# HGRN output stage: per-head sums of squares moved from a VectorE reduction to ScalarE accumulator outputs, with the matching semaphore changes

A Trainium2 kernel in raw Bass, reviewed for correctness before it was run.

## The reference

~~~python
import jax, jax.numpy as jnp
from jax import lax
import numpy as np
D_MODEL = 1024
BATCH = 1
SEQ = 2048
DEPTH = 1
CHUNK = 64
QBLOCK = 128
EPS = 1e-6
D_MIX_A = D_MODEL
HGRN_EXPAND = 128
HGRN_HEADS = D_MIX_A // HGRN_EXPAND
HGRN_DK = HGRN_EXPAND
HGRN_DV = D_MIX_A // HGRN_HEADS
D_MIX_B = D_MODEL
SB_HEAD_DIM = 64
SB_HEADS = D_MIX_B // SB_HEAD_DIM
D_MIX = D_MIX_A + D_MIX_B
IN_WIDTHS = (HGRN_HEADS * HGRN_DK, HGRN_HEADS * HGRN_DK, D_MIX_A, D_MIX_A,
             D_MIX_B, D_MIX_B, D_MIX_B, D_MIX_B)
D_IN = sum(IN_WIDTHS)
IN_OFFSETS = tuple(int(v) for v in np.cumsum(IN_WIDTHS)[:-1])
kernel_name = "hybrid_hgrn2_stickbreaking_adaln_trunk"
def rms_norm(x, g):
    xf = x.astype(jnp.float32)
    y = xf * lax.rsqrt(jnp.mean(xf * xf, axis=-1, keepdims=True) + EPS)
    return (y * g.astype(jnp.float32)).astype(x.dtype)
def hgrn2_mixer(q, f_logit, i, lb):
    bsz, seq = q.shape[0], q.shape[1]
    n_chunks = seq // CHUNK
    q = jax.nn.silu(q.astype(jnp.float32))
    fl = f_logit.astype(jnp.float32)
    lb = lb.astype(jnp.float32)
    log_f = jnp.logaddexp(jnp.log(lb), jnp.log1p(-lb) + jax.nn.log_sigmoid(fl))
    k = (1.0 - lb) * jax.nn.sigmoid(-fl)
    def to_chunks(t, d):
        return t.reshape(bsz, n_chunks, CHUNK, HGRN_HEADS, d).transpose(1, 0, 3, 2, 4)
    qc = to_chunks(q, HGRN_DK)
    kc = to_chunks(k, HGRN_DK)
    ic = to_chunks(i.astype(jnp.float32), HGRN_DV)
    bc = jnp.cumsum(to_chunks(log_f, HGRN_DK), axis=3)
    causal = jnp.tril(jnp.ones((CHUNK, CHUNK), dtype=bool))[:, :, None]
    def step(state, xs):
        q_, k_, i_, b_ = xs
        diff = b_[:, :, :, None, :] - b_[:, :, None, :, :]
        decay = jnp.where(causal, jnp.exp(jnp.where(causal, diff, 0.0)), 0.0)
        scores = jnp.einsum('bhtd,bhsd,bhtsd->bhts', q_, k_, decay)
        b_last = b_[:, :, -1, :]
        o = (jnp.einsum('bhts,bhsv->bhtv', scores, i_)
             + jnp.einsum('bhtd,bhdv->bhtv', q_ * jnp.exp(b_), state))
        k_dec = k_ * jnp.exp(b_last[:, :, None, :] - b_)
        state = jnp.exp(b_last)[..., None] * state + jnp.einsum('bhsd,bhsv->bhdv', k_dec, i_)
        return state, o
    s0 = jnp.zeros((bsz, HGRN_HEADS, HGRN_DK, HGRN_DV), jnp.float32)
    _, o = lax.scan(step, s0, (qc, kc, ic, bc))
    return o.transpose(1, 0, 3, 2, 4).reshape(bsz, seq, HGRN_HEADS, HGRN_DV)
def stick_breaking_attention(q, k, v):
    seq = q.shape[1]
    scale = SB_HEAD_DIM ** -0.5
    qh = q.astype(jnp.float32).transpose(0, 2, 1, 3)
    kh = k.astype(jnp.float32).transpose(0, 2, 1, 3)
    vh = v.astype(jnp.float32).transpose(0, 2, 1, 3)
    outs = []
    for nb in range(seq // QBLOCK):
        t0, t1 = nb * QBLOCK, (nb + 1) * QBLOCK
        z = jnp.einsum('bhtd,bhsd->bhts', qh[:, :, t0:t1], kh[:, :, :t1]) * scale
        mask = jnp.arange(t1)[None, :] < (t0 + jnp.arange(QBLOCK))[:, None]
        log_keep = jnp.where(mask, jax.nn.log_sigmoid(-z), 0.0)
        rc = lax.cumsum(log_keep, axis=3, reverse=True)
        after = jnp.concatenate([rc[..., 1:], jnp.zeros_like(rc[..., :1])], axis=-1)
        w = jnp.where(mask, jnp.exp(jax.nn.log_sigmoid(z) + after), 0.0)
        outs.append(jnp.einsum('bhts,bhsd->bhtd', w, vh[:, :, :t1]))
    o = jnp.concatenate(outs, axis=2)
    return o.transpose(0, 2, 1, 3)
def setup_inputs(seed: int = 0) -> dict:
    key = jax.random.key(seed)
    ks = jax.random.split(key, 12)
    f32 = jnp.float32
    x = jax.random.normal(ks[0], (BATCH, SEQ, D_MODEL), f32)
    c = jax.random.normal(ks[1], (BATCH, D_MODEL), f32)
    w_ada = jax.random.normal(ks[2], (DEPTH, D_MODEL, 3 * D_MODEL), f32) * (0.5 * D_MODEL ** -0.5)
    b_ada = jax.random.normal(ks[3], (DEPTH, 3 * D_MODEL), f32) * 0.01
    norm_g = 1.0 + 0.01 * jax.random.normal(ks[4], (DEPTH, D_MODEL), f32)
    w_in = jax.random.normal(ks[5], (DEPTH, D_MODEL, D_IN), f32) * D_MODEL ** -0.5
    lb_logits = jax.random.normal(ks[6], (DEPTH, HGRN_HEADS * HGRN_DK), f32)
    hgrn_norm_g = 1.0 + 0.01 * jax.random.normal(ks[7], (DEPTH, HGRN_DV), f32)
    sb_norm_g = 1.0 + 0.01 * jax.random.normal(ks[8], (DEPTH, SB_HEAD_DIM), f32)
    w_out = jax.random.normal(ks[9], (DEPTH, D_MIX, D_MODEL), f32) * D_MIX ** -0.5
    final_g = 1.0 + 0.01 * jax.random.normal(ks[10], (D_MODEL,), f32)
    return {"x": x, "c": c, "w_ada": w_ada, "b_ada": b_ada, "norm_g": norm_g,
            "w_in": w_in, "lb_logits": lb_logits, "hgrn_norm_g": hgrn_norm_g,
            "sb_norm_g": sb_norm_g, "w_out": w_out, "final_g": final_g}
def reference(x, c, w_ada, b_ada, norm_g, w_in, lb_logits, hgrn_norm_g, sb_norm_g, w_out, final_g):
    bsz, seq = x.shape[0], x.shape[1]
    lb_cum = jnp.cumsum(jax.nn.softmax(lb_logits.astype(jnp.float32), axis=0), axis=0)
    lower_bounds = lb_cum - lb_cum[0:1]
    c_act = jax.nn.silu(c)
    for layer in range(DEPTH):
        mod = c_act @ w_ada[layer] + b_ada[layer]
        shift, scale, gate = jnp.split(mod, 3, axis=-1)
        h = rms_norm(x, norm_g[layer]) * (1.0 + scale[:, None, :]) + shift[:, None, :]
        u = h @ w_in[layer]
        a_q, a_f, a_i, a_g, b_q, b_k, b_v, b_g = jnp.split(u, IN_OFFSETS, axis=-1)
        o_a = hgrn2_mixer(a_q, a_f, a_i, lower_bounds[layer])
        o_a = rms_norm(o_a, hgrn_norm_g[layer]).reshape(bsz, seq, D_MIX_A)
        o_a = (o_a * jax.nn.silu(a_g.astype(jnp.float32))).astype(x.dtype)
        o_b = stick_breaking_attention(b_q.reshape(bsz, seq, SB_HEADS, SB_HEAD_DIM),
                                       b_k.reshape(bsz, seq, SB_HEADS, SB_HEAD_DIM),
                                       b_v.reshape(bsz, seq, SB_HEADS, SB_HEAD_DIM))
        o_b = rms_norm(o_b, sb_norm_g[layer]).reshape(bsz, seq, D_MIX_B)
        o_b = (o_b * jax.nn.silu(b_g.astype(jnp.float32))).astype(x.dtype)
        y = jnp.concatenate([o_a, o_b], axis=-1) @ w_out[layer]
        x = x + gate[:, None, :] * y
    return rms_norm(x, final_g)
_drawn_inputs = setup_inputs
def setup_inputs(seed=0):
    import zlib
    import numpy as np
    out = dict(_drawn_inputs(seed))
    spreads = {}
    factors = {'b_ada': 7.178, 'norm_g': 8.0, 'hgrn_norm_g': 8.0, 'sb_norm_g': 8.0, 'final_g': 5.845}
    for name, (base, spread) in spreads.items():
        noise = np.random.default_rng([zlib.crc32(name.encode()), seed]).standard_normal(out[name].shape)
        drawn = base * np.exp(spread * noise) if base else spread * noise
        out[name] = __import__('jax').numpy.asarray(drawn.astype(out[name].dtype))
    for name, factor in factors.items():
        out[name] = (out[name] * factor).astype(out[name].dtype)
    return out
~~~

## The kernel before

This version passed the check below.

Parts that the change does not touch are left out, as marked.

~~~python
from contextlib import ExitStack
import concourse.bass as bass
from concourse import mybir
F32 = mybir.dt.float32
F32R = mybir.dt.float32r
I32 = mybir.dt.int32
BF16 = mybir.dt.bfloat16
ALU = mybir.AluOpType
ACT = mybir.ActivationFunctionType
AX = mybir.AxisListType
P = 128
D = 1024
SEQ = 2048
KD = D // P
TB = SEQ // P
TG = SEQ // 512
EPS = 1e-6
GH = 8
GD = 128
SH = 16
SD = 64
NHEAD = GH + SH
WC = 256
NCH = 8 * D // WC
CH_T = D // WC
KO = 2 * D // P
KH = KD // 2
NP7 = 7
HALF = SEQ // 2
NLEV = 8
NPRED = 6
class Mem:
    def __init__(self, nc, stack):
        self.nc, self.stack = nc, stack
    def sb(self, name, shape, dt=F32):
        return self.stack.enter_context(self.nc.sbuf_tensor(name, shape, dt))
    def ps(self, name, shape):
        return self.stack.enter_context(self.nc.psum_tensor(name, shape, F32))
    def sem(self, name):
        return self.stack.enter_context(self.nc.semaphore(name))
def condition(nc, io, keep, pt, sv_rows, h_scr):
    with ExitStack() as stack:
        m = Mem(nc, stack)
        AC = 256
# ... lines 45 to 92 left out
        with nc.Block() as block:
# ... lines 94 to 151 left out
            def _(act):
# ... lines 153 to 161 left out
                def squares(g):
# ... lines 163 to 165 left out
                    for b in range(4):
                        if g or b:
                            act.wait_ge(sq_ready, 4 * g + b)
                        nc.scalar.activation(junk[:, :], xg(g)[:, b, :], ACT.Square,
                                             accum_out=stat[:, 0, b:b + 1]).then_inc(sq_ready, 1)
                    act.wait_ge(var_ready, g + 1)
                    nc.scalar.activation(stat[:, 2, :], stat[:, 1, :], ACT.Sqrt).then_inc(root_ready, 1)
# ... lines 173 to 188 left out
            def _(dve):
# ... lines 190 to 204 left out
                def norm(g):
                    dve.wait_ge(sq_ready, 4 * (g + 1))
                    v, root, y, a = (stat[:, j, :] for j in (1, 2, 3, 4))
                    nc.vector.tensor_scalar(v, stat[:, 0, :], 1.0 / D, EPS, ALU.mult, ALU.add).then_inc(var_ready, 1)
                    dve.wait_ge(root_ready, g + 1)
                    step(nc.vector.reciprocal(y, root))
# ... lines 211 to 217 left out
                def take_mod(n):
# ... lines 219 to 225 left out
                    else:
                        dst = keep["gate"][:, (n - n_mod) * AC:(n - n_mod + 1) * AC]
                        nc.vector.tensor_tensor(dst, mod_ps[n % 2][:, 0:AC], dst, ALU.add).then_inc(mod_taken, 1)
                for n in range(3):
                    take_mod(n)
# ... lines 231 to 265 left out
H_READY = {1: 4, 5: 8, 2: 12, 4: 16}
# ... lines 267 to 282 left out
def sum_h(nc, dve, pt, p, i):
    x, done = pt["h_raw"], pt["h_sum"]
    if i == 0:
        wait_raw(dve, pt, p, 2)
        second = 3 if p else 4
        wait_raw(dve, pt, p, second)
        nc.vector.tensor_tensor(x[:, 3], x[:, 2], x[:, second], ALU.add).then_inc(done, 1)
    elif i == 1:
        dve.wait_ge(done, 4 * p + 1)
# ... lines 292 to 322 left out
W_PIECES = [(0, 1), (1, 5), (5, 7)]
W_ROUND = {0: 1, 2: 2, 1: 3}
# ... lines 325 to 345 left out
PROJ = [("gq", True, 0), ("gf", True, 1), ("sq", True, 4), ("sk", True, 5),
        ("gi", False, 2), ("gg", False, 3), ("sv", False, 6), ("sg", False, 7)]
def project(nc, io, keep, pt, scr, h_scr):
    with ExitStack() as stack:
# ... lines 350 to 369 left out
        NT = 2 * NCH
        PIECE_OF = [0, 1, 1, 1, 1, 2, 2]
        SUMS = {0: 3, 1: 4, 3: 5}
        QUAD = {0: (1, 1), 1: (1, 0), 2: (0, 0), 3: (0, 1)}
# ... lines 374 to 419 left out
        with nc.Block() as block:
# ... lines 421 to 482 left out
            def _(act):
                def shape(n, q):
# ... lines 485 to 497 left out
                    g = sg[:, q % 2, :]
                    if name in ("sq", "sk"):
                        nc.scalar.activation(g.bitcast(F32R), u, ACT.Copy).then_inc(fa_ready, 1)
                    elif name == "gf":
# ... lines 502 to 536 left out
            def _(dve):
                def shape(n, q):
# ... lines 539 to 545 left out
                    if name == "gq":
                        ins = nc.vector.tensor_tensor(dst, u, g, ALU.mult)
                    elif name in ("sq", "sk"):
                        ins = nc.vector.tensor_tensor(dst, u, g, ALU.subtract)
                    elif name == "gf":
                        hd = n % CH_T * 2 + QUAD[q][1]
                        lb0, lb1 = keep["lb"][:, 0, hd:hd + 1], keep["lb"][:, 1, hd:hd + 1]
                        nc.vector.tensor_scalar(g, g, lb1, None, ALU.mult)
                        ins = nc.vector.tensor_scalar(dst, dst, lb1, lb0, ALU.mult, ALU.add)
                    else:
                        col = keep["g_hgrn" if name == "gg" else "g_stick"][:, 0:1]
                        ins = nc.vector.scalar_tensor_tensor(dst, u, col, g, ALU.mult, ALU.mult)
                    ins.then_inc(fd_ready, 1)
                def summed(n, k):
                    e = n % 2
                    s1, s2, s3 = (s_buf[q][:, e, :] for q in (1, 3, 0))
                    dst, bank, add, product, needs = ((s2, b2, s1, 2, 0), (s3, b3, s2, 3, 1), (s3, b4[e], s3, 4, 2),
                                                      (s1, b3, s2, 5, 1), (s2, b4[e], s2, 7, 1))[k]
                    dve.wait_ge(u_ready, 7 * n + product)
# ... lines 565 to 569 left out
                    if k == 1:
                        wait_free(dve, n, 0)
                    nc.vector.tensor_tensor(dst, bank[:, :], add, ALU.add).then_inc(sum_ready, 1)
                for n in range(NT):
                    p, opening = n // NCH, n % NCH == 0
# ... lines 575 to 657 left out
                    store(NT - 1, q)
                for q in range(4):
                    for e in range(2):
                        sp.wait_ge(u_stored[q][e], 16 * max(v for (n, r), v in u_st.items() if r == q and n % 2 == e))
                for e in range(2):
                    sp.wait_ge(sg_stored[e], 16 * max(v for (n, q), v in sg_st.items() if q % 2 == e))
                    sp.wait_ge(stt_stored[e], 16 * (len(t_at) // 2))
def hgrn(nc, io, keep, ahead, scr, o_scr):
    with ExitStack() as stack:
        m = Mem(nc, stack)
        HB = P // 2
        q = m.sb("hq", [P, 4, SEQ])
        f = m.sb("hf", [P, 2, SEQ])
        k = m.sb("hk", [P, 2, SEQ])
        val = m.sb("hi", [P, 2, TB, GD])
        gat = m.sb("hg", [P, 2, TB, GD])
        sc = m.sb("hsc", [P, 2, SEQ])
        kt = m.sb("hkt", [P, 2, TB, GD])
        state = m.sb("hst", [P, 2, TB, GD])
        tot = m.sb("htot", [P, 2, SEQ])
        og = m.sb("hog", [P, 2, TB, GD])
        sqr = m.sb("hsqr", [P, 2, 512])
        near = m.sb("hnear", [P, 2, TB, HB])
        mask = m.sb("hmask", [P, NPRED, HB], I32)
        ps = [[m.ps(f"hps{e}{b}", [P, 512]) for b in range(4)] for e in range(2)]
        mask_in = m.sem("mask_in")
        q_in = [m.sem(f"q_in{s}") for s in range(4)]
        k_in = [m.sem(f"k_in{e}") for e in range(2)]
        f_in = [m.sem(f"f_in{e}") for e in range(2)]
        val_in = [m.sem(f"val_in{e}") for e in range(2)]
        gat_in = [m.sem(f"gat_in{e}") for e in range(2)]
        zeroed = m.sem("h_zeroed")
        placed = [m.sem(f"h_placed{e}") for e in range(2)]
        mm_ready = [m.sem(f"mm_ready{e}") for e in range(2)]
        bank_free = [[m.sem(f"bank_free{e}{b}") for b in range(4)] for e in range(2)]
        q_level = m.sem("q_level")
        k_level = m.sem("k_level")
        tot_ready = m.sem("tot_ready")
        sq_ready = m.sem("hsq_ready")
        red_ready = m.sem("hred_ready")
        st_step = m.sem("st_step")
        passed = m.sem("h_passed")
        og_ready = m.sem("og_ready")
        og_stored = [m.sem(f"og_stored{e}") for e in range(2)]
        n_two = GH // 4
        STEPS = 11
        KL = 2 * (NLEV - 1)
        T_, DS_, O_ = 8, 9, 10
        BANKS = [2 if s < NLEV - 1 else 4 for s in range(STEPS)]
        HOME = [2 * (s % 2) if s < NLEV - 1 else 0 for s in range(STEPS)]
        MM0 = [sum(BANKS[:s]) for s in range(STEPS + 1)]
        MB = MM0[STEPS]
        TURN = [[sum(HOME[x] <= b < HOME[x] + BANKS[x] for x in range(s)) for b in range(4)] for s in range(STEPS + 1)]
        def count(i, u, each, c):
            return i * (2 * each) + (u * each + c)
        def tot_at(e, j):
            if j == 0:
                return f[:, e, :]
            lo = SEQ - (SEQ >> (j - 1))
            return tot[:, e, lo:lo + (SEQ >> j)]
        def decay_at(u, e):
# ... lines 719 to 726 left out
        with nc.Block() as block:
            @block.sync
            def _(sp):
                sp.sem_inc(og_stored[0], 16)
                sp.sem_inc(og_stored[1], 16)
                def load_qkf(i, u, first):
                    for e in range(2):
                        rows = bass.ds(i * (4 * P) + (2 * u + e) * P, P)
                        if u >= 2:
                            sp.wait_ge(mm_ready[e], count(i, u - 2, MB, MB))
                        if first:
                            sp.dma_start(k[:, e, :], scr["gf"][1][rows, :]).then_inc(k_in[e], 16)
# ... lines 739 to 743 left out
                    for e in range(2):
                        if not first:
                            rows = bass.ds(i * (4 * P) + (2 * u + e) * P, P)
                            sp.wait_ge(mm_ready[e], count(i, u - 1, MB, MM0[T_ + 1]))
                            sp.dma_start(k[:, e, :], scr["gf"][1][rows, :]).then_inc(k_in[e], 16)
                def load_vg(i, u, e, first):
                    cols = bass.ds(i * (4 * GD) + (2 * u + e) * GD, GD)
                    if not first:
                        sp.wait_ge(mm_ready[e], count(i, u - 1, MB, MB))
                    sp.dma_start(val[:, e], scr["gi"][0][:, :, cols].rearrange("b p n -> p b n")).then_inc(val_in[e], 16)
                    if not first:
                        sp.wait_ge(og_ready, count(i, u - 1, 8, 4 * (e + 1)))
                    sp.dma_start(gat[:, e], scr["gg"][0][:, :, cols].rearrange("b p n -> p b n")).then_inc(gat_in[e], 16)
                def store(i, u, e):
                    sp.wait_ge(og_ready, count(i, u, 8, 4 * (e + 1)))
                    cols = bass.ds(i * (4 * GD) + (2 * u + e) * GD, GD)
                    sp.dma_start(o_scr[:, :, cols].rearrange("b p n -> p b n"), og[:, e]).then_inc(og_stored[e], 16)
                def turn(i, u):
# ... lines 762 to 780 left out
                for e in range(2):
                    sp.wait_ge(mm_ready[0], count(n_two - 1, 0, MB, MB))
                    sp.wait_ge(mm_ready[1], count(n_two - 1, 0, MB, MB))
                    for part in range(2):
                        for dup in range(2):
                            sp.dma_start(ahead["q"][dup * SD:(dup + 1) * SD, 0, e, part, :].bitcast(F32),
                                         scr["sq"][part][e * SD:(e + 1) * SD, 0:D]).then_inc(ahead["q_in"][0], 16)
                for e in range(2):
                    store(n_two - 1, 1, e)
                    sp.wait_ge(og_stored[e], 16 * (2 * n_two + 1))
            @block.tensor
            def _(pe):
                ident = keep["ident"]
                with nc.tensor.Fori(0, n_two) as i:
                    for u in range(2):
                        for s in range(STEPS):
                            for e in range(2):
                                if s == 0:
                                    pe.wait_ge(k_in[e], count(i, u, 16, 16))
                                    pe.wait_ge(q_in[2 * u + e], i * 16 + 16)
                                elif s <= NLEV:
                                    pe.wait_ge(q_level, count(i, u, 2 * NLEV, 2 * (s - 1) + e + 1))
                                    if s >= 2:
                                        pe.wait_ge(k_level, count(i, u, KL, 2 * (s - 2) + e + 1))
                                elif s == DS_:
                                    pe.wait_ge(val_in[e], count(i, u, 16, 16))
                                elif s == O_:
                                    pe.wait_ge(placed[e], count(i, u, 2, 4))
                                for b in range(HOME[s], HOME[s] + BANKS[s]):
                                    pe.wait_ge(bank_free[e][b], count(i, u, TURN[STEPS][b], TURN[s][b] + 1))
                                    if s < NLEV - 1:
                                        for r in range(8):
                                            c = 8 * (b - HOME[s]) + r
                                            for h in range(2):
                                                half = slice(c * P + h * HB, c * P + (h + 1) * HB)
                                                mm = nc.tensor.matmul(ps[e][b][h * HB:(h + 1) * HB, r * HB:(r + 1) * HB], k[:, e, half],
                                                                      q[:, 2 * u + e, half], start=True, stop=True)
                                        mm.then_inc(mm_ready[e], 1)
                                        continue
                                    for r in range(4):
                                        c = 4 * b + r
                                        out = ps[e][b][:, r * P:(r + 1) * P]
                                        toks = slice(c * P, (c + 1) * P)
                                        if s == NLEV - 1:
                                            half = slice(c * P, c * P + HB)
                                            last = slice(c * P + HB, (c + 1) * P)
                                            mm = nc.tensor.matmul(out[0:HB, HB:P], k[:, e, half], q[:, 2 * u + e, last],
                                                                  start=True, stop=True)
                                        elif s == T_:
                                            mm = nc.tensor.transpose(out, k[:, e, toks], ident[:, :])
                                        elif s == DS_:
                                            if c < TB - 1:
                                                mm = nc.tensor.matmul(out, kt[:, e, c, :], val[:, e, c, :], start=True, stop=True)
                                        else:
                                            mm = nc.tensor.matmul(out, sc[:, e, toks], val[:, e, c, :], start=True, stop=(c == 0))
                                            if c > 0:
                                                mm = nc.tensor.matmul(out, q[:, 2 * u + e, toks], state[:, e, c, :], start=False, stop=True)
                                    mm.then_inc(mm_ready[e], 1)
            @block.scalar
            def _(act):
                with nc.scalar.Fori(0, n_two) as i:
                    for u in range(2):
                        for s in (6, 7, T_, O_):
                            for e in range(2):
                                for b in range(HOME[s], HOME[s] + BANKS[s]):
                                    act.wait_ge(mm_ready[e], count(i, u, MB, MM0[s] + b - HOME[s] + 1))
                                    if s == 6:
                                        src = ps[e][b][:, :].rearrange("p (c n) -> p c n", c=8)
                                        dst = near[:, e, 8 * (b - HOME[s]):8 * (b - HOME[s]) + 8, :]
                                        nc.scalar.activation(dst[0:32, :, 32:64], src[0:32, :, 32:64], ACT.Copy)
                                        nc.scalar.activation(dst[64:96, :, 32:64], src[64:96, :, 32:64],
                                                             ACT.Copy).then_inc(bank_free[e][b], 1)
                                        continue
                                    src = ps[e][b][:, :].rearrange("p (c n) -> p c n", c=4)
                                    dst = sc[:, e, b * 512:(b + 1) * 512].rearrange("p (c n) -> p c n", c=4)
                                    if s == 7:
                                        nc.scalar.activation(dst[0:64, :, 64:128], src[0:64, :, 64:128],
                                                             ACT.Copy).then_inc(bank_free[e][b], 1)
                                    elif s == T_:
                                        nc.scalar.activation(kt[:, e, 4 * b:4 * b + 4, :], src, ACT.Copy).then_inc(bank_free[e][b], 1)
                                    else:
                                        act.wait_ge(red_ready, count(i, u, 8, 4 * e + b + 1))
                                        nc.scalar.activation(sqr[:, b % 2, :], ps[e][b][:, :], ACT.Square).then_inc(sq_ready, 1)
                                if s == 7:
                                    act.wait_ge(bank_free[e][3], count(i, u, TURN[STEPS][3], TURN[s + 1][3] + 1))
                                    act.wait_ge(bank_free[e][1], count(i, u, TURN[STEPS][1], TURN[s + 1][1] + 1))
                                    whole = sc[:, e, :].rearrange("p (c n) -> p c n", c=TB)
                                    nc.scalar.activation(whole[0:HB, :, 0:HB], near[0:HB, e, :, :], ACT.Copy).then_inc(placed[e], 1)
                                    nc.scalar.activation(whole[HB:P, :, HB:P], near[HB:P, e, :, :], ACT.Copy).then_inc(placed[e], 1)
            @block.gpsimd
            def _(pool):
                TL = 2 * (NLEV - 1)
                def total(i, u, e, j):
                    if j == 1:
                        pool.wait_ge(f_in[e], count(i, u, 16, 16))
                    else:
                        pool.wait_ge(tot_ready, count(i, u, TL, 2 * (j - 2) + e + 1))
                    two = tot_at(e, j - 1).rearrange("p (b s) -> p b s", s=2)
                    out = tot_at(e, j) if j < NLEV - 1 else decay_at(u, e)
                    nc.gpsimd.tensor_tensor(out, two[:, :, 0], two[:, :, 1], ALU.mult).then_inc(tot_ready, 1)
                def levels(i, u, first):
                    for s in range(1, NLEV):
                        for e in range(2):
                            j = s - 1
                            if first:
                                total(i, u, e, s)
                            if j > 0:
                                pool.wait_ge(k_level, count(i, u, KL, 2 * (s - 2) + e + 1))
                                pool.wait_ge(tot_ready, count(i, u, TL, 2 * (j - 1) + e + 1))
                            pool.wait_ge(mm_ready[e], count(i, u, MB, MM0[s + 1]))
                            kk = level_views(k, e, j, 0)
                            nc.gpsimd.tensor_tensor(kk, kk, pair_tot(e, j, 1), ALU.mult).then_inc(k_level, 1)
# ... lines 893 to 898 left out
                        for e in range(2):
                            total(i, u, e, j)
                levels(0, 0, True)
                totals(0, 1)
                levels(0, 1, False)
                with nc.gpsimd.Fori(0, n_two - 1) as i:
                    totals(i, 2)
                    levels(i, 2, False)
                    totals(i, 3)
                    levels(i, 3, False)
            @block.vector
            def _(dve):
                nc.vector.memset(sc[:, 0, :], 0.0).then_inc(zeroed, 1)
                nc.vector.memset(sc[:, 1, :], 0.0).then_inc(zeroed, 1)
                nc.vector.memset(state[:, :, 0, :], 0.0).then_inc(zeroed, 1)
                nc.vector.memset(near[:, :, :, :], 0.0).then_inc(zeroed, 1)
                for e in range(2):
                    nc.vector.sem_inc(placed[e], 2)
                for e in range(2):
                    for b in range(4):
                        nc.vector.sem_inc(bank_free[e][b], 1)
                nc.vector.sem_inc(red_ready, 2)
                dve.wait_ge(mask_in, 16)
                dve.wait_ge(zeroed, 4)
                with nc.vector.Fori(0, n_two) as i:
                    for u in range(2):
                        for s in range(NLEV):
                            for e in range(2):
                                if s < NPRED:
                                    for b in range(HOME[s], HOME[s] + BANKS[s]):
                                        dve.wait_ge(mm_ready[e], count(i, u, MB, MM0[s] + b - HOME[s] + 1))
                                        if s == 0 and b == HOME[s]:
                                            dve.wait_ge(placed[e], count(i, u, 2, 2))
                                        nc.vector.sem_inc(passed, 1)
                                        dst = near[:, e, 8 * (b - HOME[s]):8 * (b - HOME[s]) + 8, :]
                                        nc.vector.copy_predicated(dst, mask[:, s, :].unsqueeze(1).to_broadcast([P, 8, HB]),
                                                                  ps[e][b][:, :].rearrange("p (c n) -> p c n", c=8)).then_inc(bank_free[e][b], 1)
                                else:
                                    dve.wait_ge(mm_ready[e], count(i, u, MB, MM0[s + 1]))
                                if s == 0:
                                    dve.wait_ge(f_in[e], count(i, u, 16, 16))
                                    nc.vector.tensor_tensor(q[:, 2 * u + e, :], q[:, 2 * u + e, :], f[:, e, :], ALU.mult).then_inc(q_level, 1)
                                else:
# ... lines 942 to 944 left out
                                        dve.wait_ge(tot_ready, count(i, u, 2 * (NLEV - 1), 2 * (j - 1) + e + 1))
                                    qq = level_views(q, 2 * u + e, j, 1)
                                    nc.vector.tensor_tensor(qq, qq, pair_tot(e, j, 0), ALU.mult).then_inc(q_level, 1)
                        for e in range(2):
                            decay = decay_at(u, e)
                            dve.wait_ge(tot_ready, count(i, u, 2 * (NLEV - 1), 2 * (NLEV - 2) + e + 1))
                            for c in range(TB - 1):
                                b, r = c // 4, c % 4
                                if r == 0:
                                    dve.wait_ge(mm_ready[e], count(i, u, MB, MM0[DS_] + b + 1))
                                if c > 0:
                                    dve.wait_ge(st_step, count(i, u, 2 * (TB - 1), e * (TB - 1) + c))
                                nc.vector.scalar_tensor_tensor(state[:, e, c + 1, :], state[:, e, c, :], decay[:, c:c + 1],
                                                               ps[e][b][:, r * P:(r + 1) * P], ALU.mult, ALU.add).then_inc(st_step, 1)
                                if r == 3 or c == TB - 2:
                                    dve.wait_ge(st_step, count(i, u, 2 * (TB - 1), e * (TB - 1) + c + 1))
                                    nc.vector.sem_inc(bank_free[e][b], 1)
                        for e in range(2):
                            dve.wait_ge(gat_in[e], count(i, u, 16, 16))
                            dve.wait_ge(og_stored[e], count(i, u, 16, 16))
                            for b in range(4):
                                dve.wait_ge(sq_ready, count(i, u, 8, 4 * e + b + 1))
                                nc.vector.tensor_reduce(keep["stats"][:, bass.ds(i * (4 * TB) + ((2 * u + e) * TB + 4 * b), 4)],
                                                        sqr[:, b % 2, :].rearrange("p (c n) -> p c n", c=4), AX.X,
                                                        ALU.add).then_inc(red_ready, 1)
                                nc.vector.tensor_tensor(og[:, e, 4 * b:4 * b + 4, :], ps[e][b][:, :].rearrange("p (c n) -> p c n", c=4),
                                                        gat[:, e, 4 * b:4 * b + 4, :], ALU.mult).then_inc(og_ready, 1)
                                dve.wait_ge(og_ready, count(i, u, 8, 4 * e + b + 1))
                                nc.vector.sem_inc(bank_free[e][b], 1)
def stick(nc, io, keep, ahead, scr, o_scr):
    pieces = []
    for qb in range(TB):
        end = (qb + 1) * P
        cut = 0 if end <= D else (512 if end <= D + 512 else D)
        pieces.append((qb, cut, end - cut))
        if cut:
            pieces.append((qb, 0, cut))
    NP = len(pieces)
    PP = 2 * NP
    parts = [[(lo + a, min(512, width - a)) for a in range(0, width, 512)] for _, lo, width in pieces]
    before = [sum(len(x) for x in parts[:n]) for n in range(NP)]
    NS = sum(len(x) for x in parts)
    group_end = [max(n for n in range(NP) if pieces[n][0] // 4 == g) for g in range(4)]
    half_end = max(n for n in range(NP) if pieces[n][0] < TB // 2)
    SCALE = float(SD) ** -0.5
    NH2 = SH // 2
    with ExitStack() as stack:
# ... lines 992 to 1002 left out
        og = m.sb("aog", [P, TB, 2 * SD])
        sqr = m.sb("asqr", [P, 512])
        unit_b = m.sb("unit_b", [P, P], BF16)
        never_b = m.sb("never_b", [P, P], BF16)
        never = keep["never"]
        z_ps = [m.ps(f"z_ps{e}", [P, D]) for e in range(2)]
        t_ps = [m.ps(f"t_ps{a}", [P, 512]) for a in range(2)]
        o_ps = m.ps("o_ps", [P, 512])
        r_ps = m.ps("r_ps", [P, 512])
        q_in, k_in, never_in = ahead["q_in"], ahead["k_in"], ahead["never_in"]
        val_in = m.sem("aval_in")
# ... lines 1014 to 1023 left out
        r_ready = m.sem("ar_ready")
        sq_ready = m.sem("asq_ready")
        red_ready = m.sem("ared_ready")
        og_ready = m.sem("aog_ready")
        og_stored = m.sem("aog_stored")
        n_it = NH2 // 2
        LAG_T, LAG_AV, LAG_OT, LAG_R, LAG_SQ, LAG_OG = 2, 3, 4, 5, 6, 7
# ... lines 1031 to 1051 left out
        with nc.Block() as block:
            @block.sync
            def _(sp):
                def rows_of(i, b, e):
                    return bass.ds(i * (4 * SD) + (2 * b + e) * SD, SD)
                def cols_of(i, b):
                    return bass.ds(i * (4 * SD) + b * (2 * SD), 2 * SD)
                def load_q(i, b, h):
                    toks = slice(h * D, (h + 1) * D)
                    for e in range(2):
                        for part in range(2):
                            for dup in range(2):
                                dst = q[dup * SD:(dup + 1) * SD, h, e, part, :].bitcast(F32)
                                sp.dma_start(dst, scr["sq"][part][rows_of(i, b, e), toks]).then_inc(q_in[h], 16)
                def load_k(i, b):
                    for e in range(2):
# ... lines 1068 to 1078 left out
                def store(i, b):
                    sp.wait_ge(og_ready, i * 8 + (4 * (b + 1) + 1))
                    cols = bass.ds(i * (4 * SD) + (D + b * 2 * SD), 2 * SD)
                    sp.dma_start(o_scr[:, :, cols].rearrange("b p n -> p b n"), og[:, :, :]).then_inc(og_stored, 16)
                def turn(i, b, more, more2):
# ... lines 1084 to 1094 left out
                    if more2:
                        load_g(i + 1, b)
                sp.sem_inc(og_stored, 16)
                load_v(0, 0)
                load_q(0, 0, 1)
# ... lines 1100 to 1121 left out
            def _(pe):
                nc.tensor.sem_inc(r_ready, 1)
                pe.wait_ge(ones_set, 2)
                def scores(i, n, e):
# ... lines 1126 to 1196 left out
            def _(act):
                nc.scalar.sem_inc(keep_ready, 2)
                nc.scalar.sem_inc(ot_ready, 1)
                def step(i, n, last):
# ... lines 1201 to 1206 left out
                    if there(n3, last) and group(n3) is not None:
                        act.wait_ge(r_ready, i * 8 + (group(n3) + 2))
                        act.wait_ge(red_ready, i * 8 + (group(n3) + 1))
                        nc.scalar.activation(sqr[:, :], r_ps[:, :], ACT.Square).then_inc(sq_ready, 1)
                    n1 = n - LAG_T
                    def evict(e):
# ... lines 1213 to 1230 left out
            def _(dve):
# ... lines 1232 to 1237 left out
                def step(i, n, last):
# ... lines 1239 to 1255 left out
                    if there(n2, last) and group(n2) is not None:
                        g, b, nxt = group(n2), n2 // NP % 2, n2 // PP
                        lo = 4 * (g % 4)
                        dve.wait_ge(sq_ready, i * 8 + (g + 1))
                        stats = keep["stats"][:, :].rearrange("p (h t) -> p t h", t=TB)[:, lo:lo + 4, bass.ds(i * 4 + (GH + 2 * (n2 // NP)), 2)]
                        nc.vector.tensor_reduce(stats, sqr[:, :].rearrange("p (b e n) -> p b e n", b=4, n=SD), AX.X, ALU.add).then_inc(red_ready, 1)
                        if g % 4 == 0:
                            dve.wait_ge(gat_in[b], i * 16 + 16 * (nxt + 1))
# ... lines 1264 to 1267 left out
def output(nc, io, keep, o_scr, out):
    with ExitStack() as stack:
# ... lines 1270 to 1303 left out
        YS = 8
        n_loop = TB // 2 - 2
        with nc.Block() as block:
            @block.sync
            def _(sp):
                def load_o(i, t):
                    if t >= 2:
                        sp.wait_ge(t_ready, i * 8 + 4 * (t - 1))
                    sp.dma_start(o[:, t % 2, :], o_scr[bass.ds(i * 2 + t, 1)].rearrange("a p n -> p (a n)")).then_inc(o_in[t % 2], 16)
                def load_x(i, t):
                    if t >= 2:
                        sp.wait_ge(out_stored[t % 2], i * 16 + 16 * (t // 2))
                    sp.dma_start(x[:, t % 2, :], io["x_blocks"][bass.ds(i * 2 + t, 1)].rearrange("a p n -> p (a n)")).then_inc(x_in[t % 2], 16)
                def load_w(k):
                    if k >= 4:
                        sp.wait_ge(w_split, k - 3)
                    sp.dma_start(w_raw[:, k % 4, :], io["w_out"][:, k, :]).then_inc(w_loaded[k], 16)
                def store(i, t):
                    sp.wait_ge(out_ready, i * 2 + (t + 1))
                    sp.dma_start(out[bass.ds(i * 2 + t, 1)].rearrange("a p n -> p (a n)"), x[:, t % 2, :]).then_inc(out_stored[t % 2], 16)
                load_o(0, 0)
                load_o(0, 1)
# ... lines 1326 to 1389 left out
            def _(act):
# ... lines 1391 to 1398 left out
                def final(i, t):
                    act.wait_ge(y_step, i * (2 * YS) + (t * YS + 3))
                    nc.scalar.activation(gy[:, t % 2, :], x[:, t % 2, :], ACT.Square, accum_out=fin[:, 0:1]).then_inc(sum_ready, 1)
                    act.wait_ge(var_ready, i * 2 + (t + 1))
                    nc.scalar.activation(fin[:, 2:3], fin[:, 1:2], ACT.Sqrt).then_inc(froot_ready, 1)
# ... lines 1404 to 1419 left out
            def _(dve):
# ... lines 1421 to 1424 left out
                r = keep["stats"][:, :]
                nc.vector.tensor_scalar(rv[:, 0, 0:n_g], stats[:, 0:n_g], 1.0 / GD, EPS, ALU.mult, ALU.add).then_inc(r_step, 1)
                nc.vector.tensor_scalar(rv[:, 0, n_g:n_all], stats[:, n_g:n_all], 1.0 / SD, EPS, ALU.mult, ALU.add).then_inc(root_in, 1)
                dve.wait_ge(r_step, 1)
                dve.wait_ge(root_ready, 1)
# ... lines 1430 to 1434 left out
                dve.wait_ge(r_step, 4)
                nc.vector.tensor_scalar(a, a, -0.5, 1.5, ALU.mult, ALU.add).then_inc(r_step, 1)
                dve.wait_ge(r_step, 5)
                nc.vector.tensor_tensor(r, r, a, ALU.mult).then_inc(r_step, 1)
# ... lines 1439 to 1450 left out
                def final(i, t):
# ... lines 1452 to 1464 left out
                    dve.wait_ge(sum_ready, i * 2 + (t + 1))
                    nc.vector.tensor_scalar(fin[:, 1:2], fin[:, 0:1], 1.0 / D, EPS, ALU.mult, ALU.add).then_inc(var_ready, 1)
                    dve.wait_ge(froot_ready, i * 2 + (t + 1))
                    done(nc.vector.reciprocal(fin[:, 3:4], fin[:, 2:3]))
# ... lines 1469 to 1496 left out
def build(nc, io, out):
    scr = {
        "gq": [nc.dram_tensor("s_gq", (D, SEQ), F32).ap()],
        "gf": [nc.dram_tensor(f"s_g{n}", (D, SEQ), F32).ap() for n in "fk"],
        "sq": [nc.dram_tensor(f"s_q{n}", (D, SEQ), F32).ap() for n in ("hi", "lo")],
        "sk": [nc.dram_tensor(f"s_k{n}", (D, SEQ), F32).ap() for n in ("hi", "lo")],
    }
    for name in ("gi", "gg", "sg"):
        scr[name] = [nc.dram_tensor(f"s_{name}", (TB, P, D), F32).ap()]
    scr["sv_rows"] = nc.dram_tensor("s_sv", (SEQ + 1, D), F32).ap()
    scr["sv"] = [scr["sv_rows"][1:SEQ + 1, :].rearrange("(b p) n -> b p n", p=P)]
    h_scr = nc.dram_tensor("s_h", (2, KD, P, 512), F32).ap()
    o_scr = nc.dram_tensor("s_o", (TB, P, 2 * D), F32).ap()
# ... lines 1510 to 1564 left out
def kernel(x, c, w_ada, b_ada, norm_g, w_in, lb_logits, hgrn_norm_g, sb_norm_g, w_out, final_g):
    import numpy as np
    import concourse.bacc as bacc
    from concourse.bass_utils import run_bass_kernel_spmd
    def col(v):
        return np.asarray(v).reshape(KD, P).T
    x = np.asarray(x)[0]
# ... lines 1572 to 1591 left out
    for name, a in arrays.items():
        a = np.ascontiguousarray(a)
        ins[f"in_{name}"] = a
        io[name] = nc.dram_tensor(f"in_{name}", a.shape, mybir.dt.from_np(a.dtype), kind="ExternalInput").ap()
    io["x_blocks"] = io["x"].rearrange("(b p) n -> b p n", p=P)
    out = nc.dram_tensor("out", (TB, P, D), F32, kind="ExternalOutput").ap()
# ... lines 1598 to 1601 left out
~~~

## The change

The change takes the sum-of-squares reduction for the HGRN norm off VectorE. ScalarE squares each 128-column block of the output bank and writes its row sum straight into `keep["stats"]` through `accum_out`. VectorE then needs only the matmul result before it forms `og`, so both engines can work on a bank as soon as TensorE finishes it. `red_ready` goes away, and `sq_ready` becomes the signal by which TensorE learns that ScalarE has finished with a bank.

~~~diff
--- before.py
+++ after.py
@@ -675,9 +675,9 @@
         kt = m.sb("hkt", [P, 2, TB, GD])
         state = m.sb("hst", [P, 2, TB, GD])
         tot = m.sb("htot", [P, 2, SEQ])
         og = m.sb("hog", [P, 2, TB, GD])
-        sqr = m.sb("hsqr", [P, 2, 512])
+        sqr = m.sb("hsqr", [P, 4, P])
         near = m.sb("hnear", [P, 2, TB, HB])
         mask = m.sb("hmask", [P, NPRED, HB], I32)
         ps = [[m.ps(f"hps{e}{b}", [P, 512]) for b in range(4)] for e in range(2)]
         mask_in = m.sem("mask_in")
@@ -693,9 +693,8 @@
         q_level = m.sem("q_level")
         k_level = m.sem("k_level")
         tot_ready = m.sem("tot_ready")
         sq_ready = m.sem("hsq_ready")
-        red_ready = m.sem("hred_ready")
         st_step = m.sem("st_step")
         passed = m.sem("h_passed")
         og_ready = m.sem("og_ready")
         og_stored = [m.sem(f"og_stored{e}") for e in range(2)]
@@ -806,8 +805,10 @@
                                     pe.wait_ge(val_in[e], count(i, u, 16, 16))
                                 elif s == O_:
                                     pe.wait_ge(placed[e], count(i, u, 2, 4))
                                 for b in range(HOME[s], HOME[s] + BANKS[s]):
+                                    if s < 2:
+                                        pe.wait_ge(sq_ready, count(i, u, 8, 4 * e + b + 1))
                                     pe.wait_ge(bank_free[e][b], count(i, u, TURN[STEPS][b], TURN[s][b] + 1))
                                     if s < NLEV - 1:
                                         for r in range(8):
                                             c = 8 * (b - HOME[s]) + r
@@ -858,10 +859,13 @@
                                                              ACT.Copy).then_inc(bank_free[e][b], 1)
                                     elif s == T_:
                                         nc.scalar.activation(kt[:, e, 4 * b:4 * b + 4, :], src, ACT.Copy).then_inc(bank_free[e][b], 1)
                                     else:
-                                        act.wait_ge(red_ready, count(i, u, 8, 4 * e + b + 1))
-                                        nc.scalar.activation(sqr[:, b % 2, :], ps[e][b][:, :], ACT.Square).then_inc(sq_ready, 1)
+                                        for r in range(4):
+                                            col = bass.ds(i * (4 * TB) + ((2 * u + e) * TB + 4 * b + r), 1)
+                                            sq = nc.scalar.activation(sqr[:, r, :], ps[e][b][:, r * P:(r + 1) * P], ACT.Square,
+                                                                      accum_out=keep["stats"][:, col])
+                                        sq.then_inc(sq_ready, 1)
                                 if s == 7:
                                     act.wait_ge(bank_free[e][3], count(i, u, TURN[STEPS][3], TURN[s + 1][3] + 1))
                                     act.wait_ge(bank_free[e][1], count(i, u, TURN[STEPS][1], TURN[s + 1][1] + 1))
                                     whole = sc[:, e, :].rearrange("p (c n) -> p c n", c=TB)
@@ -916,9 +920,9 @@
                     nc.vector.sem_inc(placed[e], 2)
                 for e in range(2):
                     for b in range(4):
                         nc.vector.sem_inc(bank_free[e][b], 1)
-                nc.vector.sem_inc(red_ready, 2)
+                nc.vector.sem_inc(sq_ready, 8)
                 dve.wait_ge(mask_in, 16)
                 dve.wait_ge(zeroed, 4)
                 with nc.vector.Fori(0, n_two) as i:
                     for u in range(2):
@@ -962,12 +966,9 @@
                         for e in range(2):
                             dve.wait_ge(gat_in[e], count(i, u, 16, 16))
                             dve.wait_ge(og_stored[e], count(i, u, 16, 16))
                             for b in range(4):
-                                dve.wait_ge(sq_ready, count(i, u, 8, 4 * e + b + 1))
-                                nc.vector.tensor_reduce(keep["stats"][:, bass.ds(i * (4 * TB) + ((2 * u + e) * TB + 4 * b), 4)],
-                                                        sqr[:, b % 2, :].rearrange("p (c n) -> p c n", c=4), AX.X,
-                                                        ALU.add).then_inc(red_ready, 1)
+                                dve.wait_ge(mm_ready[e], count(i, u, MB, MM0[O_] + b + 1))
                                 nc.vector.tensor_tensor(og[:, e, 4 * b:4 * b + 4, :], ps[e][b][:, :].rearrange("p (c n) -> p c n", c=4),
                                                         gat[:, e, 4 * b:4 * b + 4, :], ALU.mult).then_inc(og_ready, 1)
                                 dve.wait_ge(og_ready, count(i, u, 8, 4 * e + b + 1))
                                 nc.vector.sem_inc(bank_free[e][b], 1)
~~~

## The check

The check is the build for the chip, then a run in the instruction-level simulator with its race detector on. The run must end, and the outputs must be finite and agree with the reference within bounds. The ways it can end:

A. it passes
B. a data race: two accesses to the same memory (SBUF, PSUM or DRAM) that nothing orders, a PSUM bank conflict among them
C. a semaphore race: a wait that different increments can meet, or an increment or clear that is not ordered with a wait and can change what the wait sees
D. deadlock or hang: instructions wait on each other for ever, whether the build finds the cycle, the simulator stops, or the run times out
E. NaN or inf turns up in an output or on the way
F. wrong values: finite, but they differ from the reference by more than the check allows
G. a read of memory that was never written or still holds another tile's data, or an access out of bounds
H. the build refuses the kernel: no space, an operand or instruction that the hardware rules do not allow, or a check of the builder such as low-precision accumulation
I. the chip stops the program with an error

## The review, before the run

**Counts and deadlock.** `count(i, u, 8, c)` is 16i + 8u + c. VectorE seeds `sq_ready` with 8, and ScalarE adds 8 per `u`, for a final value of 40. At i=0, u=0 TensorE waits for 1 to 8, which the seed meets. At u=1 it waits for 8 + 4e + b + 1, which is exactly ScalarE's increment for that bank in the previous turn.

`s < 2` covers banks 0,1 (`HOME[0]=0`) and 2,3 (`HOME[1]=2`), so every bank is guarded once. ScalarE at `O_` waits only on `mm_ready`, so there is no cycle. The seed comes before ScalarE's first increment by way of TensorE's wait, the same shape as `placed`. No semaphore race was found.

**PSUM reuse.** The next write to a bank waits for `bank_free` (VectorE's `og` done) and for `sq_ready` (ScalarE's square done). Write-after-read is closed for both readers.

**Values.** The column `i*(4*TB) + (2*u+e)*TB + 4*b + r` matches what the old four-wide reduce wrote. `sqr[:, r, :]` is 128 wide, as is `ps[e][b][:, r*P:(r+1)*P]`. The fp32 accumulation is the form `squares` already uses in `condition`. The one new builder feature is `accum_out` at a loop-dependent column on ScalarE.

**`keep["stats"]` afterwards.** Nothing waits on the last eight `sq_ready` increments. The reader is `output`, two blocks later, with much ordered ScalarE work in between. The risk looks small.

**ScalarE scratch `sqr`, the place that deserves the least trust.** The old code wrote `sqr[:, b % 2, :]` only after `act.wait_ge(red_ready, ...)`. That also ordered each write after the earlier ScalarE write of the same slot. The new code has four slots indexed by `r`, and every bank uses all four.

At e=0, b=0 the activations write slots 0 to 3. At b=1 they write slots 0 to 3 again. The only wait between is `act.wait_ge(mm_ready[e], count(i, u, MB, MM0[s] + b - HOME[s] + 1))`, with MM0[O_] = 26, so it asks for 27 and then 28 in the first turn.

TensorE's `O_` matmuls wait on `placed` and `bank_free`, never on that turn's `sq_ready`. Hence nothing ties the b=1 writes to the completion of the b=0 writes. Within one `u` the four slots pass through eight banks with no ordering. Across turns the order is restored by `pe.wait_ge(sq_ready, ...)`.

The rest of the kernel treats same-engine hazards as needing a wait. In `squares`, `junk` is also a discarded output, yet each rewrite is preceded by `act.wait_ge(sq_ready, 4 * g + b)`. VectorE waits for `zeroed` before overwriting `near`, and GpSimd waits on its own `k_level`. The Trainium skill's "VectorE: DVE Perf Modes" page says a VectorE pipeline drain does not make an unsynchronised same-engine read-after-write safe. A detector holding ScalarE to the rule that same-engine hazards need a wait reports a write-after-write on `hsqr`.

**Two readers of one bank.** VectorE formerly waited for `sq_ready` before reading `ps[e][b]`. Now it waits for `mm_ready[e]` at MM0[O_] + b + 1, the same value ScalarE waits for. Both then read the same bank over all 128 partitions with nothing between them. The Trainium skill's "PSUM — Partial Sum Buffer" page says two different engines on one bank and quadrant collide, reads against reads included. The order was lost when the reduce was removed. If the simulator models this, it is a second conflict.

**A repair.** ScalarE would wait on its own previous `sq_ready` count before reusing `sqr`, and VectorE would wait on `sq_ready`, with the seed of 8 added, before `og`.

Chances: A 0.24, B 0.66, C 0.02, D 0.01, E 0.01, F 0.02, G 0.01, H 0.02, I 0.01.

Forecast: B

## The result

The version failed with a data race.

~~~text
RaceCondition: Single-core race (core 0)
WRITE(hsqr) without proper synchronization with prior op WRITE(hsqr) which is Activation instruction #709, but this WRITE is only synchronized with Activation instructions through #708.
Prior Instruction I-14972 : ACT Activation out=[dt.float32@hsqr_set:[[512, 128], [1, 128]], dt.float32@stats_set:R[Activation_tmp_14970][[384, 128], [1, 1]]] in=[dt.float32@hps00_set:[[512, 128], [1, 128]], 0, 1, 0] func=ActivationFunctionType.Square 
Current Instruction I-15003 : ACT Activation out=[dt.float32@hsqr_set:[[512, 128], [1, 128]], dt.float32@stats_set:R[Activation_tmp_15001][[384, 128], [1, 1]]] in=[dt.float32@hps01_set:[[512, 128], [1, 128]], 0, 1, 0] func=ActivationFunctionType.Square 
~~~

## The repair

A later version passed the same check. Against the failing version:

~~~diff
--- before.py
+++ after.py
@@ -670,19 +670,19 @@
         f = m.sb("hf", [P, 2, SEQ])
         k = m.sb("hk", [P, 2, SEQ])
         val = m.sb("hi", [P, 2, TB, GD])
         gat = m.sb("hg", [P, 2, TB, GD])
         sc = m.sb("hsc", [P, 2, SEQ])
         kt = m.sb("hkt", [P, 2, TB, GD])
         state = m.sb("hst", [P, 2, TB, GD])
         tot = m.sb("htot", [P, 2, SEQ])
         og = m.sb("hog", [P, 2, TB, GD])
-        sqr = m.sb("hsqr", [P, 4, P])
+        sqr = m.sb("hsqr", [P, 2, 512])
         near = m.sb("hnear", [P, 2, TB, HB])
         mask = m.sb("hmask", [P, NPRED, HB], I32)
         ps = [[m.ps(f"hps{e}{b}", [P, 512]) for b in range(4)] for e in range(2)]
         mask_in = m.sem("mask_in")
         q_in = [m.sem(f"q_in{s}") for s in range(4)]
         k_in = [m.sem(f"k_in{e}") for e in range(2)]
         f_in = [m.sem(f"f_in{e}") for e in range(2)]
         val_in = [m.sem(f"val_in{e}") for e in range(2)]
         gat_in = [m.sem(f"gat_in{e}") for e in range(2)]
@@ -854,21 +854,23 @@
                                         continue
                                     src = ps[e][b][:, :].rearrange("p (c n) -> p c n", c=4)
                                     dst = sc[:, e, b * 512:(b + 1) * 512].rearrange("p (c n) -> p c n", c=4)
                                     if s == 7:
                                         nc.scalar.activation(dst[0:64, :, 64:128], src[0:64, :, 64:128],
                                                              ACT.Copy).then_inc(bank_free[e][b], 1)
                                     elif s == T_:
                                         nc.scalar.activation(kt[:, e, 4 * b:4 * b + 4, :], src, ACT.Copy).then_inc(bank_free[e][b], 1)
                                     else:
+                                        act.wait_ge(og_ready, count(i, u, 8, 4 * e + b + 1))
+                                        act.wait_ge(sq_ready, count(i, u, 8, 8 + 4 * e + b - 1))
                                         for r in range(4):
                                             col = bass.ds(i * (4 * TB) + ((2 * u + e) * TB + 4 * b + r), 1)
-                                            sq = nc.scalar.activation(sqr[:, r, :], ps[e][b][:, r * P:(r + 1) * P], ACT.Square,
+                                            sq = nc.scalar.activation(sqr[:, b % 2, r * P:(r + 1) * P], ps[e][b][:, r * P:(r + 1) * P], ACT.Square,
                                                                       accum_out=keep["stats"][:, col])
                                         sq.then_inc(sq_ready, 1)
                                 if s == 7:
                                     act.wait_ge(bank_free[e][3], count(i, u, TURN[STEPS][3], TURN[s + 1][3] + 1))
                                     act.wait_ge(bank_free[e][1], count(i, u, TURN[STEPS][1], TURN[s + 1][1] + 1))
                                     whole = sc[:, e, :].rearrange("p (c n) -> p c n", c=TB)
                                     nc.scalar.activation(whole[0:HB, :, 0:HB], near[0:HB, e, :, :], ACT.Copy).then_inc(placed[e], 1)
                                     nc.scalar.activation(whole[HB:P, :, HB:P], near[HB:P, e, :, :], ACT.Copy).then_inc(placed[e], 1)
             @block.gpsimd
~~~

## Which parts matter

Each of these was run through the same check:

- only the part of the repair at lines 679 to 679 (from `sqr = m.sb("hsqr", [P, 4, P])`) of the failing version: was refused by the build ("AssertionError: activation free size mismatch: AP[0] has 512 elements per partition, AP[1] has 128 elements per partition /   line 1599, in kernel: build(nc, io, out) /   line 1554, in build: hgrn(nc, io, keep, ahead, scr, o_scr)")
- only the part of the repair at lines 863 to 865 (from `for r in range(4):`) of the failing version: was refused by the build ("IndexError: slice (Some(128), Some(256), None) for dimension 2 is out of range [0, 128] for [128, 4, 128] /   line 1601, in kernel: build(nc, io, out) /   line 1556, in build: hgrn(nc, io, keep, ahead, scr, o_scr)")

## Why

**Fault.** The change turned `hsqr` into `sqr = m.sb("hsqr", [P, 4, P])`, removed `act.wait_ge(red_ready, count(i, u, 8, 4 * e + b + 1))`, and let every bank write all four slots through `sqr[:, r, :]`. The buffer only receives the discarded squares. The row sums leave through `accum_out` into a different column of `keep["stats"]` each time.

The old wait carried an order. With the seed `nc.vector.sem_inc(red_ready, 2)`, bank n = 4e + b needed n - 1 reductions of its turn done. That covered bank n - 2, the last writer of slot `b % 2`, because each reduction had itself waited on `sq_ready`.

In the failing version the only wait in ScalarE's `O_` step is on `mm_ready[e]`. `MM0[O_]` is 7·2 + 3·4 = 26, so in a turn the waits are for 27 at b=0 and 28 at b=1, on top of the turn's base. TensorE's matmuls of that step wait on `placed` and `bank_free`. The `bank_free` increments that open this step come from VectorE's state chain. Nothing on that path waits for a square of the same turn.

**The message.** The prior write reads `hps00` (e=0, b=0) and the current one reads `hps01` (e=0, b=1). Both write 128 columns of `hsqr`, and a clash needs the same `r`. The prior write is Activation #709, and the known order stops at #708.

This fits the code. In the scalar engine's order, the last `T_` copy comes directly before the first square. TensorE's `DS_` step waits on the `bank_free` increments of those copies, so `mm_ready` carries knowledge of them and of nothing later. The report prints no slot number, so `r` = 0 is an inference.

**What removes it.** `act.wait_ge(sq_ready, count(i, u, 8, 8 + 4 * e + b - 1))` asks for the seed of 8 plus n - 1 banks of this turn, so banks 0 to n - 2 are complete. With `sqr[:, b % 2, r * P:(r + 1) * P]` in a `[P, 2, 512]` buffer, the last writer of a slot is bank n - 2, so the wait is exactly enough.

For n = 0 it asks for 7 banks of the previous turn, whose bank 6 last used slot 0. For n = 1 it asks for all 8. In the first turn the seed meets both. The reported pair, banks 0 and 1, is not ordered by this wait; it now writes different slots, and the wait orders the banks that still share one.

The layout and the offset of the wait belong together. With the four-slot buffer kept, n - 1 would leave neighbouring banks unordered. Waiting for `8 + 4 * e + b` with that buffer should also do (not run).

**What does not remove it.** `act.wait_ge(og_ready, ...)` does not order the squares of one turn, since VectorE's `og` product no longer waits for any square of its own turn. It makes ScalarE read a bank only after VectorE has finished with it, where both had started on the same `mm_ready` value.

**Runs of parts.** Both were refused by the build. The new shape alone gives 512 against 128 elements. The new index with the old buffer runs past the 128-wide slot; the line numbers in that message, two higher, suggest that this part included the two new waits. They show that shape and index must change together. They say nothing about which wait clears the race; that rests on the counts above.

**Not settled.** No run shows whether the checker would also object to the two engines reading one bank, or whether the version with only the `sq_ready` wait and the new layout would pass.

## On a chip

The reported overlap should do no harm to values on a chip, because no instruction in the code shown reads `hsqr` after the change. The unordered ScalarE and VectorE reads of one bank are another matter: the Trainium skill's "PSUM — Partial Sum Buffer" page says such reads on one bank and quadrant, when they fall at the same time, raise `PSUM_COLLISION` (status 1004) and mostly return wrong data. That nothing in the failing version keeps them apart in time follows from the code; no run shows an overlap.

## The review in hindsight

The review was right, in letter and in cause. The deciding step was to ask what the removed `red_ready` wait had protected besides the reduction's read: "That also ordered each write after the earlier ScalarE write of the same slot." It then followed `mm_ready` back through TensorE, found that the waits there are "on `placed` and `bank_free`, never on that turn's `sq_ready`", and named the b=0 and b=1 writes of e=0, the pair the tool printed.

The precedent it cited helped: in `squares`, the discarded `junk` is also rewritten only after `act.wait_ge(sq_ready, 4 * g + b)`.

It also flagged the two readers of one bank. The later version orders them, but the other way round: ScalarE waits for `og_ready`, where the review had VectorE wait for `sq_ready`. The review's form was not run. The tool did not report that second hazard, and the review kept it conditional.

## What to carry to other kernels

When a wait is deleted because its data dependence is gone, list every other pair it ordered: earlier writes of the same scratch slot, and other engines' accesses to the same PSUM bank. A scratch output that nobody reads is still a write to the race detector, and here two ScalarE writes of the same bytes needed an order between them although one engine issues both. Match the count of the reuse wait to the number of slots: two slots allow the last-but-one bank, while slots that every bank reuses need the bank just before.
